# A change to a kernel

A Trainium2 kernel in Tile. Each change is traced through the code before it is run; then its result is given, and at the end why.

## The inputs

From the reference program:

~~~python
D_MODEL = 1024
BATCH = 1
SEQ = 256
DEPTH = 2
N_META = 16
BLOCK = 128
PAD = BLOCK - N_META
ROPE_THETA = 10000.0
NORM_EPS = 1e-6
MASK_VALUE = -1e30
MLA_HEADS = 8
MLA_Q_LORA = 256
MLA_KV_LORA = 128
MLA_NOPE = 64
MLA_ROPE = 32
MLA_V = 64
MLA_QK = MLA_NOPE + MLA_ROPE
SB_HEADS = 8
SB_HEAD_DIM = 64
DIFF_HEADS = 4
DIFF_HEAD_DIM = 64
DIFF_V_DIM = 2 * DIFF_HEAD_DIM
N_BRANCHES = 3
MLA_OUT = MLA_HEADS * MLA_V
SB_OUT = SB_HEADS * SB_HEAD_DIM
DIFF_QK = DIFF_HEADS * 2 * DIFF_HEAD_DIM
DIFF_OUT = DIFF_HEADS * DIFF_V_DIM
BRANCH_WIDTH = MLA_OUT + SB_OUT + DIFF_OUT
D_FF = 4 * D_MODEL
IN_SIZES = (MLA_Q_LORA, MLA_KV_LORA, MLA_ROPE,
            SB_OUT, SB_OUT, SB_OUT,
            DIFF_QK, DIFF_QK, DIFF_OUT,
            N_BRANCHES * D_MODEL)
IN_COLS = sum(IN_SIZES)
MOBA_HEAD_DIM = 128
MOBA_HEADS = D_MODEL // (2 * MOBA_HEAD_DIM)
MOBA_BLOCK = 256
MOBA_TOPK = 3
MOBA_QBLOCK = 32
GLA_DV = 128
GLA_HEADS = D_MODEL // (2 * GLA_DV)
GLA_DK = GLA_DV // 2
def setup_inputs(seed=0):
    out = dict(first_inputs(seed))
    for name, value in second_inputs(seed + 1).items():
        if name != "x":
            out[name + "_2"] = value
    return out
def setup_inputs(seed=0):
    import zlib
    import numpy as np
    out = dict(_drawn_inputs(seed))
    spreads = {}
    factors = {'mla_cq_norm_g': 8.0,
     'mla_ckv_norm_g': 6.136,
     'mla_q_norm_g': 8.0,
     'mla_k_norm_g': 7.693,
     'diff_q_norm_g': 3.447,
     'diff_k_norm_g': 3.57,
     'diff_out_norm_g': 3.11,
     'gate_b': 6.011,
     'rpe_bias_2': 10.772,
     'ev_gk_b_2': 8.0,
     'ev_norm_2': 27.923,
     'od_a_log_2': 3.989,
     'od_norm_2': 34.313}
    for name, (base, spread) in spreads.items():
        noise = np.random.default_rng([zlib.crc32(name.encode()), seed]).standard_normal(out[name].shape)
        drawn = base * np.exp(spread * noise) if base else spread * noise
        out[name] = __import__('jax').numpy.asarray(drawn.astype(out[name].dtype))
    for name, factor in factors.items():
        out[name] = (out[name] * factor).astype(out[name].dtype)
    return out
~~~

## The kernel

This version passes the check below. Parts that the changes do not touch are left out, as marked.

~~~python
import math
from contextlib import ExitStack
import numpy as np
import concourse.bass as bass
import concourse.tile as tile
from concourse import mybir
F32 = mybir.dt.float32
F32R = mybir.dt.float32r
BF16 = mybir.dt.bfloat16
I32 = mybir.dt.int32
AF = mybir.ActivationFunctionType
ALU = mybir.AluOpType
AX = mybir.AxisListType
PSUM = bass.MemoryType.PSUM
MUL, ADD, SUB, MAX = ALU.mult, ALU.add, ALU.subtract, ALU.max
LNEXP, EXPTANH, SILU = "natural_log_exp_and_others", "exp_and_others", "silu_and_others"
TABLED = (AF.Exp, AF.Ln, AF.Tanh, AF.Silu)
D = 1024
KD = 8
T = 272
S = 256
NM = 16
NEG = -1e30
EPS = 1e-6
# ... lines 25 to 34 left out
def constants():
# ... lines 36 to 66 left out
    mm = np.where(kk <= q, f(0), f(NEG))
# ... lines 68 to 70 left out
    ms = np.where(np.arange(16)[:, None] < np.arange(16)[None, :], f(0), f(NEG))
# ... lines 72 to 84 left out
    sq = np.zeros((128, 10, 8), f)
    for p in range(128):
# ... lines 87 to 89 left out
        for ch in range(2):
            sq[p, 4 + ch, 4 * ch + p // 32] = 1
    c["selq"] = sq.reshape(128, 80)
# ... lines 93 to 103 left out
def constants2():
# ... lines 105 to 107 left out
    c["ident"] = np.eye(128, dtype=f)
    c["ones"] = np.ones((128, 128), f)
# ... lines 110 to 152 left out
def masks2():
# ... lines 154 to 157 left out
    c["ident"] = np.eye(128, dtype=f)
    c["ones"] = np.ones((128, 128), f)
# ... lines 160 to 163 left out
def pack(d):
    off, o = {}, 0
    for n, a in d.items():
        off[n] = (o, a.shape[1])
        o += a.shape[1]
# ... lines 169 to 176 left out
def layout2(f, o):
    def t2(a):
        return np.concatenate([colvec(a[l]) for l in range(2)], 1)
    def rows(a, r0, n):
        m = np.zeros((128, a.shape[1]), np.float32)
# ... lines 182 to 216 left out
def prep(i):
# ... lines 218 to 221 left out
    o["xT"] = tok.T.reshape(8, 128, T).transpose(1, 0, 2)
# ... lines 223 to 242 left out
    sm = []
    for l in range(2):
        qg, kg = f["mla_q_norm_g"][l], f["mla_k_norm_g"][l]
        dq, dk = f["diff_q_norm_g"][l], f["diff_k_norm_g"][l]
        lam = np.zeros((128, 4), np.float32)
        lam[:64] = f["diff_lambda"][l].T
        sm += [colvec(f["ln1_g"][l]), colvec(f["mla_cq_norm_g"][l]), colvec(f["mla_ckv_norm_g"][l]),
               np.tile(qg[:64], 2)[:, None], np.tile(qg[64:], 4)[:, None],
               np.tile(kg[:64], 2)[:, None], np.tile(kg[64:], 4)[:, None],
               np.tile(dq, 2)[:, None], np.tile(dk, 2)[:, None],
               lam, f["diff_out_norm_g"][l][:, None], colvec(f["gate_b"][l]), colvec(f["ln2_g"][l])]
    o["small"] = np.concatenate(sm, 1)
# ... lines 255 to 258 left out
SM_NAMES = [("ln1", 8), ("cqg", 2), ("ckvg", 1), ("qng", 1), ("qrg", 1), ("kng", 1), ("krg", 1), ("dqg", 1),
            ("dkg", 1), ("lam", 4), ("dog", 1), ("gb", 24), ("ln2", 8)]
SM_W = sum(n for _, n in SM_NAMES)
class Prog:
    def __init__(self, tc, ap, dbg=None):
        self.tc, self.nc, self.ap, self.dbg = tc, tc.nc, ap, dbg or {}
        self.cur_set, self.in_set = None, []
    def mm(self, out, lhsT, rhs, start=True, stop=True, **k):
        self.nc.tensor.matmul(out, lhsT=lhsT, rhs=rhs, start=start, stop=stop, skip_group_check=True, **k)
    def act(self, out, src, func, **k):
        i = self.nc.scalar.activation(out, src, func, **k).ins
        if func in TABLED and not self.tc.in_control_flow:
            if self.cur_set:
                self.after(i, self.cur_set)
            self.in_set.append(i)
# ... lines 274 to 281 left out
    def split(self, hi, lo, src):
        self.act(hi, src, AF.Copy)
        self.nc.vector.tensor_tensor(lo, src, hi.bitcast(F32), op=SUB)
    def wload(self, src, n):
        nc = self.nc
        raw = self.p_wraw.tile([128, 1024], F32, name="wraw")
        nc.sync.dma_start(out=raw[:, :n], in_=src)
        hi = self.p_whl.tile([128, 1024], F32R, name="whi")
        lo = self.p_whl.tile([128, 1024], F32R, name="wlo")
        self.split(hi[:, :n], lo[:, :n], raw[:, :n])
        return hi, lo
    def lin(self, ps, w, xh, xl, nk, first=True, last=True):
        hi, lo = w
        for k in range(nk):
            c = slice(k * 128, (k + 1) * 128)
            self.mm(ps, hi[:, c], xh(k), first and k == 0, False)
            self.mm(ps, hi[:, c], xl(k), False, False)
            self.mm(ps, lo[:, c], xh(k), False, last and k == nk - 1)
    def rsq(self, out, ps, scale, newton=False, eps=EPS):
        nc = self.nc
        n = [ps.shape[0], ps.shape[1]]
        if not newton:
            self.act(out, ps, AF.Ln, scale=scale, bias=self.eps[:n[0]])
# ... lines 305 to 312 stand in the diff
        nc.vector.tensor_tensor(v, v, y, op=MUL)
        nc.vector.tensor_scalar(v, v, -0.5, 1.5, op0=MUL, op1=ADD)
        nc.vector.tensor_tensor(out, y, v, op=MUL)
    def dump(self, name, tile_ap):
        if name in self.dbg:
            self.nc.gpsimd.dma_start(out=self.ap[name], in_=tile_ap)
    def pool(self, ctx, name, bufs, **k):
        return ctx.enter_context(self.tc.tile_pool(name=name, bufs=bufs, **k))
    def load_consts(self, pool, name, table):
# ... lines 322 to 325 left out
    def load_masks(self, pool, tmp, name, table):
        off, w = pack(table)
        raw = tmp.tile([128, 1024], F32, name="wraw")[:, :w]
        self.nc.scalar.dma_start(out=raw, in_=self.ap[name])
        t = pool.tile([128, w], BF16, name=name)
        self.nc.vector.tensor_copy(t, raw)
        return {n: t[:, o:o + w] for n, (o, w) in off.items()}
    def setup(self, ctx):
        nc, ap = self.nc, self.ap
        self.p_res = self.pool(ctx, "res", 1)
        self.eps = self.p_res.tile([128, 1], F32, name="eps")
        nc.vector.memset(self.eps, EPS)
# ... lines 338 to 345 left out
    def pools1(self, ctx):
        nc, ap = self.nc, self.ap
        P = lambda *a, **k: self.pool(ctx, *a, **k)
# ... lines 349 to 351 left out
        self.p_tmp = P("tmp", 3)
        self.p_tmp3 = P("tmp3", 3)
        self.p_one = P("one", 1)
        self.p_L = P("L", 2)
        self.p_qk = P("qk", 2)
        self.p_v = P("v", 2)
        self.p_P = P("P", 1)
        self.p_g = P("g", 3)
        self.cb = self.p_c.tile([128, D], F32, name="cb")
        nc.scalar.dma_start(out=self.cb, in_=ap["c"].broadcast_to([128, D]))
# ... lines 362 to 365 left out
        self.ps_s = P("pss", 1, space=PSUM)
        self.ps_q = P("psq", 1, space=PSUM)
        self.ps_a = P("psa", 4, space=PSUM)
        nc.sync.dma_start(out=self.xT, in_=ap["xT"])
        sm = self.p_c.tile([128, 2 * SM_W], F32, name="sm")
        nc.scalar.dma_start(out=sm, in_=ap["small"])
        self.c = self.load_consts(self.p_c, "cst", CONST)
        self.sm = []
        off = 0
        for l in range(2):
            d = {}
            for n, w in SM_NAMES:
                d[n] = sm[:, off:off + w]
                off += w
            self.sm.append(d)
        self.identb = self.p_c.tile([128, 128], BF16, name="identb")
        nc.vector.tensor_copy(self.identb, self.c["ident"])
# ... lines 383 to 404 stand in the diff
        for t in range(2):
            ps = self.ps_s.tile([128, 512], F32, name="s")
            for c in range(4):
                nc.tensor.transpose(ps[:, c * 128:(c + 1) * 128], src[:, c, t * 128:(t + 1) * 128], self.c["ident"])
            nc.vector.tensor_copy(v[:, t], ps)
        z = self.meta_bd(src, heads, dv)
        vm = self.p_v.tile([128, 512], F32, name="vm")
        ps = self.ps_s.tile([128, 512], F32, name="s")
        n = heads // groups * NM
        for c in range(4):
            g = c * groups // 4
            nc.tensor.transpose(ps[:n, c * 128:(c + 1) * 128], z[:, c, g * n:(g + 1) * n], self.c["ident"])
        nc.vector.tensor_copy(vm[:n], ps[:n])
        return v, vm
    def meta_bd(self, src, heads, dv):
        nc = self.nc
        z = self.p_one.tile([128, 4, 128], F32, name="zbd")
        nc.gpsimd.memset(z, 0.0)
        per = 128 // dv
        for h in range(heads):
            c, r = h // per, (h % per) * dv
            nc.vector.tensor_copy(z[r:r + dv, c, h * NM:(h + 1) * NM], src[r:r + dv, c, S:T])
        return z
    def block1(self, l):
        nc, c, sm = self.nc, self.c, self.sm[l]
        ap = self.ap
# ... lines 431 to 437 stand in the diff
            ps = self.ps_mm.tile([128, 512], F32, name="mm")[:, :n]
            self.lin(ps, w, lambda k: hh[:, k, :n], lambda k: hl[:, k, :n], KD)
            return ps
        def small_norm(raw, ps_list, g, n, dim):
            ss = self.ps_s.tile([128, 512], F32, name="s")[:, :n]
            m = len(ps_list)
            for j, ps in enumerate(ps_list):
                nc.vector.tensor_copy(raw[:, j, :n], ps)
# ... lines 446 to 455 stand in the diff
        cql = self.p_P.tile([128, 2, T], F32R, name="cql", tag="P1")
# ... lines 457 to 475 stand in the diff
                self.mm(q.k, c["selk"][:rows, j * 8:(j + 1) * 8], sq[:rows], False, False)
            def query(q, ps, j):
                sq = tmp3.tile([128, T], F32, name="sq")[:, :N]
                self.act(sq, ps, AF.Square)
                w = c["selq"][:, (q.sel0 + j) * 8:(q.sel0 + j + 1) * 8]
                for ti, (t0, tn) in enumerate(tiles):
                    self.mm(q.q[:tn, ti * 8:ti * 8 + 8], sq[:, t0:t0 + tn], w, False, False)
# ... lines 483 to 499 stand in the diff
            ps = self.ps_s.tile([128, 512], F32, name="s")[:, :n]
            self.mm(ps, c["r%d" % d], src)
            t = tmp3.tile([128, T], F32, name="rt", tag="f")[:, :n]
            nc.vector.tensor_tensor(t, ps, c["sin%d" % d][:, :n], op=MUL)
            if not isinstance(dst, list):
                nc.vector.tensor_tensor(dst, src, c["cos%d" % d][:, :n], op=MUL)
                nc.vector.tensor_tensor(dst, dst, t, op=ADD)
                return
# ... lines 508 to 520 stand in the diff
        for j in range(8):
            ps = self.ps_mm.tile([128, 512], F32, name="mm")[:, :T]
            self.lin(ps, (wu[0][:, j * 128:], wu[1][:, j * 128:]), lambda k: ckh[:, 0], lambda k: ckl[:, 0], 1)
            if j < 4:
                sa.key(ps, j)
                self.act(kn[:, j], ps, AF.Copy, scale=sm["kng"])
            else:
                nc.vector.tensor_copy(vA[:, j - 4], ps)
        v_a = self.transpose_v(vA, 8, 64, 2)
        qa = one.tile([96, 8, T], F32, name="qa")
        wq = [self.wload(ap["w_uq"][l][:, 3 * j:3 * j + 3].rearrange("p m k c -> p (m k c)"), 768) for j in range(2)]
        for j in range(6):
            hi, lo = wq[j // 3]
            o = (j % 3) * 256
            ps = self.ps_mm.tile([128, 512], F32, name="mm")[:, :N]
            self.lin(ps, (hi[:, o:], lo[:, o:]), lambda k: cqh[:, k, :N], lambda k: cql[:, k, :N], 2)
            sa.query(ps, j)
            if j < 4:
                for i in range(2):
                    p = slice(64 * i, 64 * i + 64)
                    self.act(qa[:64, 2 * j + i, :N], ps[p], AF.Copy, scale=sm["qng"][p])
            else:
                t = tmp3.tile([128, T], F32, name="pre", tag="f")[:, :N]
                self.act(t, ps, AF.Copy, scale=sm["qrg"])
                rope([qa[64:96, 4 * (j - 4) + i, :N] for i in range(4)], t, 32, N)
        rqa = sa.queries(96)
        spread = sa.keys(96)
        ka = one.tile([96, 8, T], F32, name="ka")
        for j in range(4):
            ps = spread(2 * j, 2)
            for i in range(2):
                p = slice(64 * i, 64 * i + 64)
                nc.vector.tensor_tensor(ka[:64, 2 * j + i], kn[p, j], ps[p], op=MUL)
        for j in range(2):
            ps = spread(4 * j, 4)
            for i in range(4):
                p = slice(32 * i, 32 * i + 32)
                nc.vector.tensor_tensor(ka[64:96, 4 * j + i], krr[p], ps[p], op=MUL)
        outh = one.tile([128, 12, T], F32R, name="outh")
        outl = one.tile([128, 12, T], F32R, name="outl")
        def softmax(rq, g, score):
            P, sums = {}, {}
            for ti, (t0, tn) in enumerate(tiles):
                rs4 = rq[:tn, ti, 4 * g:4 * g + 4]
                mx = tmp.tile([128, 4], F32, name="mx")[:tn]
                sums[ti] = s4 = tmp.tile([128, 4], F32, name="sm%d" % ti)[:tn]
                if ti == 2:
                    ps = self.ps_a.tile([128, 512], F32, name="a")[:tn, :64]
                    for h in range(4):
                        score(ps[:, h * NM:(h + 1) * NM], 4 * g + h, t0, tn, S, NM, h == 0, False)
# ... lines 571 to 577 stand in the diff
                    nc.vector.tensor_reduce(s4, e, AX.X, ADD)
                else:
                    P[ti] = self.p_P.tile([128, 4, T], F32, name="P%d" % ti)
                    k0 = 0 if ti == 0 else 128
                    for h in range(4):
                        ps = self.ps_a.tile([128, 512], F32, name="a")[:, :T]
                        score(ps[:, k0:T], 4 * g + h, t0, tn, k0, T - k0, True, False)
                        self.mm(ps[:, t0:t0 + 128], self.identb, self.mb["mcaus"], False, True)
                        nc.vector.tensor_reduce(mx[:, h:h + 1], ps[:, k0:T], AX.X, MAX, negate=True)
                        nc.vector.tensor_tensor(mx[:, h:h + 1], mx[:, h:h + 1], rs4[:, h:h + 1], op=MUL)
                        self.act(P[ti][:, h, k0:T], ps[:, k0:T], AF.Exp, bias=mx[:, h:h + 1],
                                             scale=rs4[:, h:h + 1], accum_out=s4[:, h:h + 1])
                nc.vector.reciprocal(s4, s4)
            return P, sums
        def pv(P, v, g, hg, dv):
            vt, vm = v
            hm = hg * NM
            x1 = self.p_P.tile([128, 4, 128], F32, name="pt1")
            x0 = self.p_P.tile([128, 4, 256], F32, name="pt0")
            xm = self.p_P.tile([64, T], F32, name="ptm")
            ident = c["ident"]
            ps = self.ps_a.tile([128, 512], F32, name="a")
            for j in range(hg):
                nc.tensor.transpose(ps[:, j * 128:(j + 1) * 128], P[0][:, j, 0:128], ident)
            nc.vector.tensor_copy(x1[:, :hg].rearrange("p a b -> p (a b)"), ps[:, :hg * 128])
            for i in range(hg // 2):
                ps = self.ps_a.tile([128, 512], F32, name="a")
                for j in range(4):
                    nc.tensor.transpose(ps[:, j * 128:(j + 1) * 128], P[j % 2][:, i * 2 + j // 2, 128:256], ident)
                self.act(x0[:, i * 2:i * 2 + 2].rearrange("p a b -> p (a b)"), ps, AF.Copy)
            ps = self.ps_a.tile([128, 512], F32, name="a")[:, :T]
            for ti, (t0, tn) in enumerate(tiles):
                src = P[ti][:, 0:hg] if ti == 2 else P[ti][:, 0:hg, S:T]
                m = tmp.tile([128, 64], F32, name="pmeta")[:tn, :hm]
                nc.vector.tensor_copy(m.rearrange("p (h k) -> p h k", h=hg), src)
                nc.tensor.transpose(ps[:hm, t0:t0 + tn], m, ident[:tn, :tn])
            nc.vector.tensor_copy(xm[:hm, :N], ps[:hm, :N])
            for ch in range(2 * g, 2 * g + 2):
                o = self.ps_a.tile([128, 512], F32, name="a")[:, :N]
                for h in range(hg * g, hg * g + hg):
                    if h * dv // 128 != ch:
                        continue
                    r = h * dv % 128
                    cs = slice(h * dv, (h + 1) * dv)
                    self.mm(o[r:r + dv], vm[:hm, cs], xm[:hm, :N], True, False)
                    self.mm(o[r:r + dv, 0:256], vt[:, 1, cs], x0[:, h - hg * g], False, False)
                    self.mm(o[r:r + dv, 0:128], vt[:, 0, cs], x1[:, h - hg * g], False, True)
                yield ch, o
        def attn_mla():
            def score(ps, h, t0, tn, k0, kn_, start, stop):
                self.mm(ps, qa[:, h, t0:t0 + tn], ka[:, h, k0:k0 + kn_], start, stop)
            for g in range(2):
                P, r = softmax(rqa, g, score)
                for h in range(4):
                    for ti in range(2):
                        k0 = 0 if ti == 0 else 128
                        nc.vector.tensor_scalar(P[ti][:, h, k0:T], P[ti][:, h, k0:T], r[ti][:, h:h + 1], None, op0=MUL)
                if not last:
                    nc.vector.tensor_tensor(P[2], P[2], r[2][:, :, None].to_broadcast([16, 4, NM]), op=MUL)
                for ch, o in pv(P, v_a, g, 4, 64):
                    self.split(outh[:, ch, :N], outl[:, ch, :N], o)
        def attn_diff():
            def score(ps, m, t0, tn, k0, kn_, start, stop):
                self.mm(ps, dq[:, m // 2, t0:t0 + tn], self.kpad[:, m, k0:k0 + kn_], start, stop)
            for g in range(2):
                P, r = softmax(rqd, g, score)
                for ti in range(len(tiles)):
                    tn = tiles[ti][1]
                    rr = r[ti].rearrange("p (h j) -> p h j", j=2)
                    nc.vector.tensor_scalar(rr[:, :, 1], rr[:, :, 1], nlam[:tn], None, op0=MUL)
                    k0 = 128 if ti == 1 else 0
                    k1 = NM if ti == 2 else T
                    for h in range(2):
                        w = P[ti][:, h, k0:k1]
                        a = tmp3.tile([128, T], F32, name="dw", tag="f")[:tn, k0:k1]
                        nc.vector.tensor_scalar(a, P[ti][:, 2 * h + 1, k0:k1], r[ti][:, 2 * h + 1:2 * h + 2], None, op0=MUL)
                        nc.vector.scalar_tensor_tensor(w, P[ti][:, 2 * h, k0:k1], r[ti][:, 2 * h:2 * h + 1], a, op0=MUL, op1=ADD)
                for ch, o in pv(P, v_c, g, 2, 128):
                    s2 = tmp3.tile([128, T], F32, name="sq")[:, :N]
                    self.act(s2, o, AF.Square)
                    ss = self.ps_a.tile([128, 512], F32, name="a")[:, :N]
                    self.mm(ss, c["ones"], s2)
                    rs = tmp.tile([128, T], F32, name="rs1", tag="t")[:, :N]
                    self.rsq(rs, ss, 1.0 / 128)
                    of = tmp3.tile([128, T], F32, name="hf", tag="f")[:, :N]
                    nc.vector.scalar_tensor_tensor(of, o, dog, rs, op0=MUL, op1=MUL)
                    self.split(outh[:, 8 + ch, :N], outl[:, 8 + ch, :N], of)
        attn_mla()
# ... lines 666 to 683 stand in the diff
                dst = g if b else acc[:, m, :N]
# ... lines 685 to 699 stand in the diff
            t = tmp3.tile([128, T], F32, name="pre", tag="f")
            self.act(t, ps, AF.Copy, scale=sm["dkg"])
            rope(dk[:, j], t, 64, T)
        rqd = sd.queries(64)
        spread = sd.keys(64)
        for j in range(4):
            ps = spread(2 * j, 2)
            for i in range(2):
                p = slice(64 * i, 64 * i + 64)
# ... lines 709 to 715 stand in the diff
        for j in range(2):
            nc.vector.tensor_tensor(pr[:, j:j + 1], sm["lam"][:64, 2 * j:2 * j + 1], sm["lam"][:64, 2 * j + 1:2 * j + 2], op=MUL)
        ps = self.ps_s.tile([128, 512], F32, name="s")[:, :2]
        self.mm(ps, c["ones"][:64], pr)
        le = tmp.tile([128, 2], F32, name="le")
        self.act(le, ps, AF.Exp)
        nlam = tmp.tile([128, 1], F32, name="nlam")
        nc.vector.tensor_tensor(nlam, le[:, 1:2], le[:, 0:1], op=SUB)
        nc.vector.tensor_scalar(nlam, nlam, -lam_init, None, op0=ADD)
        dog = tmp.tile([128, 1], F32, name="dog")
        nc.vector.tensor_scalar(dog, sm["dog"], 1.0 - lam_init, None, op0=MUL)
# ... lines 727 to 743 stand in the diff
        for h in range(8):
            p = slice(64 * (h % 2), 64 * (h % 2) + 64)
            nc.vector.tensor_copy(kbd[p, h // 2, h * NM:(h + 1) * NM], sk[p, h, S:T])
        zm = self.ps_q.tile([128, 512], F32, name="k")[:, :N]
        for j in range(4):
            self.mm(zm, kbd[:, j], sq[:, j, :N], j == 0, j == 3 and last)
        if not last:
            self.mm(zm[:, S:T], self.identb, self.mb["mmetaT"], False, True)
        def softplus(dst, z):
            t = self.p_L.tile([128, 384], F32, name="spt")[:z.shape[0], :z.shape[1]]
            self.act(t, z, AF.Abs)
            self.act(t, t, AF.Exp, scale=-1.0)
            self.act(t, t, AF.Ln, bias=1.0)
# ... lines 757 to 760 left out
        aT = [self.p_P.tile([128, 2, 384], F32, name="aT%d" % g, tag=tg) for g, tg in enumerate(("P0", "P1", "pt0", "aT"))]
        for h in range(8):
            j = h // 2
            z = self.ps_a.tile([128, 512], F32, name="a")[:, :384]
            self.mm(z[:, 0:128], sk[:, h, 0:128], sq[:, j, 0:128], True, False)
            self.mm(z[:, 0:128], self.identb, self.mb["mstrT"], False, False)
            self.mm(z[:, 128:384], sk[:, h, 128:256], sq[:, j, 0:256], False, False)
# ... lines 768 to 772 left out
            self.act(aT[h // 2][:, h % 2], z, AF.Exp)
# ... lines 774 to 776 left out
        am = tmp.tile([128, T], F32, name="am", tag="t")[:, :N]
        self.act(am, zm, AF.Exp)
        vt, vm = v_b
        for ch in range(4):
            o = self.ps_a.tile([128, 512], F32, name="a")[:, :N]
            for h in (2 * ch, 2 * ch + 1):
                r = 64 * (h % 2)
                cs = slice(h * 64, (h + 1) * 64)
                self.mm(o[r:r + 64], vm[:, cs], am, True, False)
                self.mm(o[r:r + 64, 0:256], vt[:, 1, cs], aT[h // 2][:, h % 2, 128:384], False, False)
                self.mm(o[r:r + 64, 0:128], vt[:, 0, cs], aT[h // 2][:, h % 2, 0:128], False, True)
            self.split(outh[:, 4 + ch, :N], outl[:, 4 + ch, :N], o)
        merge(2)
        merge(1)
        mh = one.tile([128, KD, T], F32R, name="mh", tag="ka")
        ml = one.tile([128, KD, T], F32R, name="ml", tag="hl")
        for m in range(8):
            self.act(mh[:, m, :N], acc[:, m, :N], AF.Copy, scale=-1.0)
            nc.vector.scalar_tensor_tensor(ml[:, m, :N], acc[:, m, :N], -1.0, mh[:, m, :N].bitcast(F32), op0=MUL, op1=SUB)
        for m in range(8):
            w = self.wload(ap["w_out"][l, m].rearrange("p k c -> p (k c)"), 1024)
# ... lines 798 to 815 stand in the diff
            fh = one.tile([128, 12, T], F32R, name="fh", tag="outh")
            fl = one.tile([128, 12, T], F32R, name="fl", tag="outl")
            for m in range(fn):
                w = self.wload(ap["w_ff1"][l, f0 + m].rearrange("p k c -> p (k c)"), 1024)
                ps = self.ps_mm.tile([128, 512], F32, name="mm")[:, :N]
                self.lin(ps, w, lambda k: hh[:, k, :N], lambda k: hl[:, k, :N], KD)
                rl = tmp3.tile([128, T], F32, name="rl", tag="f")[:, :N]
                self.act(rl, ps, AF.Relu)
                r2 = tmp3.tile([128, T], F32, name="hf", tag="f")[:, :N]
                nc.vector.tensor_tensor(r2, rl, rl, op=MUL)
                self.split(fh[:, m, :N], fl[:, m, :N], r2)
                next(ada, None)
            for m in range(8):
                ps = self.ps_mm.tile([128, 512], F32, name="mm")[:, :N]
# ... lines 830 to 834 left out
                f = tmp3.tile([128, T], F32, name="f2", tag="f")[:, :N]
                nc.vector.tensor_tensor(f, ps, ms, op=MUL)
                nc.gpsimd.tensor_tensor(self.xT[:, m, :N], self.xT[:, m, :N], f, op=ADD)
                next(ada, None)
        self.dump("dbg_x%d" % l, self.xT[:, :, :S])
    def ada(self, l):
        nc, m = self.nc, self.modT[l]
        for n in range(0, 48, 2):
            w = self.p_one.tile([128, 2, D], F32, name="aw", tag=("qa", "ka")[n // 2 % 2])
# ... lines 844 to 851 left out
    def pools2(self, ctx, nw):
        P = lambda *a, **k: self.pool(ctx, *a, **k)
        self.p_wraw = P("wraw", nw)
        self.p_whl = P("whl", nw)
        self.p_tmp = P("tmp", 3)
        self.p_tmp3 = P("tmp3", 3)
        self.p_one = P("one", 1)
# ... lines 859 to 864 left out
    def layer_norm(self, t, g, b):
        nc, ones = self.nc, self.c2["ones"]
        ps = self.ps_s.tile([128, 512], F32, name="s")[:, :S]
        for k in range(KD):
            self.mm(ps, ones, t[:, k], k == 0, k == KD - 1)
        ss = self.ps_s.tile([128, 512], F32, name="s")[:, :S]
        for k in range(KD):
            nc.vector.scalar_tensor_tensor(t[:, k], ps, -1.0 / D, t[:, k], op0=MUL, op1=ADD)
            sq = self.p_tmp3.tile([128, T], F32, name="sq")[:, :S]
            self.act(sq, t[:, k], AF.Square)
            self.mm(ss, ones, sq, k == 0, k == KD - 1)
        rs = self.p_tmp.tile([128, T], F32, name="lnr", tag="t")[:, :S]
        self.rsq(rs, ss, 1.0 / D, newton=True, eps=1e-5)
        for k in range(KD):
            nc.vector.scalar_tensor_tensor(t[:, k], t[:, k], g[:, k:k + 1], rs, op0=MUL, op1=MUL)
            self.act(self.x[:, k], t[:, k], AF.Identity, bias=b[:, k:k + 1])
    def halves(self):
        a, b = slice(0, 128), slice(128, 256)
        return ((a, b), (b, a)) if self.rot else ((slice(0, S), slice(0, S)),)
    def mixer_in(self, l):
        nc = self.nc
        hh = self.p_one.tile([128, KD, S], F32R, name="hh", tag="hh")
        hl = self.p_one.tile([128, KD, S], F32R, name="hl", tag="hl")
        m = self.modT[l]
        for k in range(KD):
            h = self.p_tmp3.tile([128, T], F32, name="hf", tag="f")[:, :S]
            for dst, src in self.halves():
                nc.vector.tensor_scalar(h[:, dst], self.x[:, k, src], m[:, 8 + k:9 + k], m[:, k:k + 1], op0=MUL, op1=ADD)
            self.split(hh[:, k], hl[:, k], h)
        def proj(src):
            w = self.wload(src.rearrange("p k c -> p (k c)"), 1024)
            ps = self.ps_mm.tile([128, 512], F32, name="mm")[:, :S]
            self.lin(ps, w, lambda k: hh[:, k], lambda k: hl[:, k], KD)
            return ps
        return proj
    def mixer_out(self, l, w, oh, ol, tag="res"):
        nc = self.nc
        t = self.p_one.tile([128, KD, S], F32, name="res", tag=tag)
# ... lines 903 to 907 left out
            ps = self.ps_mm.tile([128, 512], F32, name="mm")[:, :S]
# ... lines 909 to 911 left out
    def gated_norm(self, o, w, gate, oh, ol):
        nc = self.nc
        sq = self.p_tmp3.tile([128, T], F32, name="sq")[:, :S]
        self.act(sq, o, AF.Square)
        ss = self.ps_s.tile([128, 512], F32, name="s")[:, :S]
        self.mm(ss, self.c2["ones"], sq)
        rs = self.p_tmp.tile([128, T], F32, name="gnr", tag="t")[:, :S]
        self.rsq(rs, ss, 1.0 / 128)
        of = self.p_tmp3.tile([128, T], F32, name="of", tag="f")[:, :S]
        nc.vector.scalar_tensor_tensor(of, o, w, rs, op0=MUL, op1=MUL)
        nc.vector.tensor_tensor(of, of, gate, op=MUL)
        self.split(oh, ol, of)
    def mixer_even(self, l):
        nc, ap, c, sm = self.nc, self.ap, self.c2, self.sm2
        with ExitStack() as ctx:
            self.pools2(ctx, 3)
            P = lambda *a, **k: self.pool(ctx, *a, **k)
            self.ps_mm = P("psmm", 2, space=PSUM)
            self.ps_s = P("pss", 2, space=PSUM)
            self.ps_a = P("psa", 4, space=PSUM)
            one, tmp, tmp3 = self.p_one, self.p_tmp, self.p_tmp3
            p_P = P("P", 2)
            ce = self.load_consts(one, "cste", CONSTE)
            A = lambda: self.ps_a.tile([128, 512], F32, name="a")
            ident = c["ident"]
            ps = A()[:4, :384]
            self.mm(ps, sm["rpe"][:32], ce["rpeoh"][:32])
            row = tmp.tile([4, 384], F32, name="brow")
            nc.vector.tensor_tensor(row, ps, ce["rpemask"][:4], op=ADD)
            scr = P("scr", 1, space=bass.MemoryType.DRAM).tile([4, 384], F32, name="scr")
            nc.scalar.dma_start(out=scr, in_=row)
# ... lines 943 to 947 left out
            proj = self.mixer_in(l)
# ... lines 949 to 951 left out
            for j in range(4):
                self.act(silu[:, j], proj(W[20 + j]), AF.Silu)
# ... lines 954 to 959 left out
            gk = one.tile([128, 2, S], F32, name="gk")
            nc.vector.tensor_copy(glr, proj(W[24])[:16])
            for j in range(2):
                nc.vector.tensor_copy(gq[:, j], proj(W[12 + j]))
            for j in range(2):
                nc.vector.tensor_copy(gk[:, j], proj(W[14 + j]))
            def values(base):
                vT = one.tile([128, 4, S], F32, name="vT")
                v = p_P.tile([128, 2, 512], F32, name="v")
                for j in range(4):
                    self.act(vT[:, j], proj(W[base + j]), AF.Copy)
                for t in range(2):
                    ps = A()
                    for j in range(4):
                        nc.tensor.transpose(ps[:, j * 128:(j + 1) * 128], vT[:, j, t * 128:(t + 1) * 128], ident)
                    nc.vector.tensor_copy(v[:, t], ps)
                return v
            g2 = tmp.tile([128, 2, S], F32, name="g2")
            ps = A()
            for j in range(2):
                self.mm(ps[:, j * S:(j + 1) * S], sm["gkw"][:16, j * 128:(j + 1) * 128], glr)
            u = one.tile([128, 2, S], F32, name="u")
            for j in range(2):
                self.act(u[:, j], ps[:, j * S:(j + 1) * S], AF.Identity, bias=sm["gkb"][:, j:j + 1])
            self.act(g2, u, AF.Abs)
            self.act(g2, g2, AF.Exp, scale=-1.0)
            self.act(g2, g2, AF.Ln, bias=1.0)
            nc.vector.scalar_tensor_tensor(u.rearrange("p a b -> p (a b)"), u.rearrange("p a b -> p (a b)"), 0.0,
                                           g2.rearrange("p a b -> p (a b)"), op0=ALU.min, op1=SUB)
            gN = one.tile([128, 2, S], F32, name="gN")
            ps = A()
            for t in range(2):
                for j in range(2):
                    nc.tensor.transpose(ps[:, t * S + j * 128:t * S + (j + 1) * 128], u[:, j, t * 128:(t + 1) * 128], ident)
# ... lines 994 to 1002 left out
            self.act(flat(eb), bT, AF.Exp)
            self.act(flat(enb), bT, AF.Exp, scale=-1.0)
            ke = one.tile([128, 4, S], F32, name="ke")
            nc.gpsimd.memset(ke, 0.0)
            for h in range(4):
                p = slice(64 * (h % 2), 64 * (h % 2) + 64)
                nc.vector.tensor_tensor(ke[p, h], gk[p, h // 2], enb[p, h // 2], op=MUL)
            self.act(flat(enb), sT, AF.Exp)
            nc.vector.tensor_tensor(flat(gk), flat(gk), flat(enb), op=MUL)
# ... lines 1012 to 1015 left out
            for t in range(2):
                for j in range(2):
                    nc.tensor.transpose(ps[:, t * S + j * 128:t * S + (j + 1) * 128], gk[:, j, t * 128:(t + 1) * 128], ident)
# ... lines 1019 to 1021 left out
            for t in range(2):
                ps = A()
                for h in range(4):
                    ts = slice(t * 128, (t + 1) * 128)
                    self.mm(ps[:, h * 128:(h + 1) * 128], ke[:, h, ts], qe[:, h // 2, ts])
                a = one.tile([128, 4, 128], F32, name="at%d" % t)
                nc.vector.tensor_tensor(a, ps.rearrange("p (h i) -> p h i", h=4),
                                        c["cum"][:, None, :].to_broadcast([128, 4, 128]), op=MUL)
# ... lines 1030 to 1087 left out
    def mixer_odd(self, l):
        nc, ap, c, sm, mb = self.nc, self.ap, self.c2, self.sm2, self.mb2
        with ExitStack() as ctx:
            self.pools2(ctx, 3)
            P = lambda *a, **k: self.pool(ctx, *a, **k)
# ... lines 1093 to 1095 left out
            one, tmp, tmp3 = self.p_one, self.p_tmp, self.p_tmp3
            co = self.load_consts(one, "csto", CONSTO)
            A = lambda: self.ps_a.tile([128, 512], F32, name="a")
            ident = c["ident"]
            W = ap["od_in"]
            proj = self.mixer_in(l)
# ... lines 1102 to 1108 left out
            ss = self.ps_s.tile([128, 512], F32, name="s")[:16, :S]
# ... lines 1110 to 1121 left out
            for n, dst in ((0, qT), (1, kT)):
                for h in range(8):
                    conv(8 * n + h, dst[:, h])
                    sq = tmp3.tile([128, T], F32, name="sq")[:, :S]
# ... lines 1126 to 1304 left out
                    po = self.ps_mm.tile([128, 512], F32, name="mm")[:, :256]
# ... lines 1306 to 1329 left out
    def moe(self, l):
        nc, ap, c, sm, mb = self.nc, self.ap, self.c2, self.sm2, self.mb2
        ident = c["ident"]
        with ExitStack() as ctx:
            P = lambda *a, **k: self.pool(ctx, *a, **k)
# ... lines 1335 to 1341 left out
            with ExitStack() as c1:
# ... lines 1343 to 1365 left out
                hh = p1.tile([128, KD, S], F32R, name="hh")
                hl = p1.tile([128, KD, S], F32R, name="hl")
# ... lines 1368 to 1375 left out
                        ps = self.ps_mm.tile([128, 512], F32, name="mm")[:, :S]
                        self.lin(ps, w, lambda k: hh[:, k], lambda k: hl[:, k], KD)
                        pp.append(ps)
                    s = self.p_tmp3.tile([128, T], F32, name="ss", tag="f")[:, :S]
# ... lines 1380 to 1385 left out
                        ps = self.ps_mm.tile([128, 512], F32, name="mm")[:, :S]
# ... lines 1387 to 1400 left out
    def route(self, l, lg, p, A):
        nc, c, sm, mb = self.nc, self.c2, self.sm2, self.mb2
        v = nc.vector
        ident = c["ident"]
# ... lines 1405 to 1408 left out
        self.act(f2(sc), lg, AF.Tanh, scale=0.5)
# ... lines 1410 to 1418 left out
        B = [128, 2, 8, 8]
# ... lines 1420 to 1446 left out
        ps = A()[:, :128]
# ... lines 1448 to 1451 left out
        v.scalar_tensor_tensor(f2(pp), ps, 1.0, f2(M), op0=ADD, op1=MUL)
        ps, pw = A()[:64, :S], A()[:64, :S]
# ... lines 1454 to 1461 left out
        ps = A()[:64, :2]
# ... lines 1463 to 1470 left out
        ps = A()[:64, :2]
# ... lines 1472 to 1480 left out
        ps = A()[:, :2 * NX]
# ... lines 1482 to 1485 left out
        ps = A()
# ... lines 1487 to 1491 left out
        ps = A()[:1, :32]
# ... lines 1493 to 1498 left out
    def experts(self, l, R, acc, hNh, hNl, p_w, Q):
        nc, ap, c = self.nc, self.ap, self.c2
        ident, identb = c["ident"], self.identb2
# ... lines 1502 to 1510 left out
        def gather(col, n):
            Dm = p_d.tile([128, 2, 4, 64], F32R, name="D")[:, :, :n]
            B = [128, 2, n, 64]
# ... lines 1514 to 1597 left out
    def run(self):
        nc, ap = self.nc, self.ap
        with ExitStack() as ctx:
            self.setup(ctx)
            self.xT = self.p_res.tile([128, KD, T], F32, name="xT")
# ... lines 1603 to 1643 left out
~~~

## The check

Each version is built for the chip and then run in the instruction-level simulator with its race detector on. The run must end, and the outputs must be finite and agree with the reference within bounds. A version can fail by a data race, a semaphore race, a deadlock, NaN or inf, wrong values, a read of memory that it has not written, or a refusal by the build. The simulator fills memory that was never written with NaN and refuses most reads of bytes that still belong to an earlier tile. Tile gives a tile its slot at its first write; tiles of one tag take their slots in the order in which the code first writes them, while other ready work may be reordered; a deadlock over slots is found when the kernel is built.

## Change 1, to the kernel above

~~~diff
--- before.py
+++ after.py
@@ -305,8 +305,14 @@
             self.act(out, out, AF.Exp, scale=-0.5)
             return
         v = self.p_tmp.tile([128, T], F32, name="rs_v", tag="t")[:n[0], :n[1]]
-        y = self.p_tmp.tile([128, T], F32, name="rs_y", tag="t")[:n[0], :n[1]]
-        nc.vector.tensor_scalar(v, ps, scale, eps, op0=MUL, op1=ADD)
+        if isinstance(eps, float):
+            nc.vector.tensor_scalar(v, ps, scale, eps, op0=MUL, op1=ADD)
+        else:
+            nc.vector.scalar_tensor_tensor(v, ps, scale, eps, op0=MUL, op1=ADD)
+        self.rsqrt(out, v)
+    def rsqrt(self, out, v):
+        nc = self.nc
+        y = self.p_tmp.tile([128, T], F32, name="rs_y", tag="t")[:v.shape[0], :v.shape[1]]
         self.act(y, v, AF.Ln)
         self.act(y, y, AF.Exp, scale=-0.5)
         nc.vector.tensor_tensor(v, v, y, op=MUL)
@@ -383,22 +389,22 @@
         self.mb = self.load_masks(self.p_c, self.p_wraw, "masks", MASKS)
         self.kpad = self.p_c.tile([128, 8, T], F32, name="kpad")
         nc.gpsimd.memset(self.kpad, 0.0)
-    def norm_in(self, g, N):
-        nc = self.nc
+    def scaled(self, g, N):
+        nc, one = self.nc, self.p_one
+        hh = one.tile([128, KD, T], F32R, name="hh")
+        hl = one.tile([128, KD, T], F32R, name="hl")
         ss = self.ps_s.tile([128, 512], F32, name="s")[:, :N]
+        for k in range(KD):
+            x, gk = self.xT[:, k, :N], g[:, k:k + 1]
+            self.act(hh[:, k, :N], x, AF.Copy, scale=gk)
+            nc.vector.scalar_tensor_tensor(hl[:, k, :N], x, gk, hh[:, k, :N].bitcast(F32), op0=MUL, op1=SUB)
         for k in range(KD):
             sq = self.p_tmp3.tile([128, T], F32, name="sq")[:, :N]
             self.act(sq, self.xT[:, k, :N], AF.Square)
             self.mm(ss, self.c["ones"], sq, k == 0, k == KD - 1)
-        rs = self.p_one.tile([128, T], F32, name="rs")[:, :N]
-        self.rsq(rs, ss, 1.0 / D, newton=True)
-        hh = self.p_one.tile([128, KD, T], F32R, name="hh")
-        hl = self.p_one.tile([128, KD, T], F32R, name="hl")
-        for k in range(KD):
-            h = self.p_tmp3.tile([128, T], F32, name="hf", tag="f")[:, :N]
-            nc.vector.scalar_tensor_tensor(h, self.xT[:, k, :N], g[:, k:k + 1], rs, op0=MUL, op1=MUL)
-            self.split(hh[:, k, :N], hl[:, k, :N], h)
-        return hh, hl
+        ms = one.tile([128, T], F32, name="ms")[:, :N]
+        nc.vector.tensor_scalar(ms, ss, 1.0 / D, EPS, op0=MUL, op1=ADD)
+        return hh, hl, ms
     def transpose_v(self, src, heads, dv, groups):
         nc = self.nc
         v = self.p_v.tile([128, 2, 512], F32, name="v")
@@ -431,7 +437,18 @@
         last = l == 1
         N = S if last else T
         one, tmp, tmp3 = self.p_one, self.p_tmp, self.p_tmp3
-        hh, hl = self.norm_in(sm["ln1"], T)
+        hh, hl, ms = self.scaled(sm["ln1"], T)
+        epv = one.tile([128, T], F32, name="epv")
+        nc.vector.tensor_scalar(epv, ms, EPS, None, op0=MUL)
+        rs = one.tile([128, T], F32, name="rs")
+        self.rsqrt(rs, ms)
+        ps = self.ps_s.tile([128, 512], F32, name="s")[:, :4]
+        nc.vector.memset(ps, 0.0)
+        for ti, t0 in enumerate((0, 128, 256)):
+            tn = min(128, T - t0)
+            self.mm(ps[:tn, ti:ti + 1], epv[:1, t0:t0 + tn], c["ones"][:1, :1])
+        ept = one.tile([128, 4], F32, name="ept")
+        nc.vector.tensor_copy(ept, ps)
         first = {"cq": 0, "ckv": 2, "kr": 3, "dq": 4, "dk": 8, "sbq": 12, "sbk": 16, "sbv": 20, "dv": 24, "g": 28}
         def proj(what, j, n):
             w = self.wload(ap["w_in"][l, first[what] + j].rearrange("p k c -> p (k c)"), 1024)
@@ -446,10 +463,10 @@
                 sq = tmp3.tile([128, T], F32, name="sq")[:, :n]
                 self.act(sq, ps, AF.Square)
                 self.mm(ss, c["ones"], sq, j == 0, j == m - 1)
-            rs = tmp.tile([128, T], F32, name="rs1", tag="t")[:, :n]
-            self.rsq(rs, ss, 1.0 / dim, newton=True)
+            r = tmp.tile([128, T], F32, name="rs1", tag="t")[:, :n]
+            self.rsq(r, ss, 1.0 / dim, newton=True, eps=epv[:, :n])
             for j in range(m):
-                nc.vector.scalar_tensor_tensor(raw[:, j, :n], raw[:, j, :n], g[:, j:j + 1], rs, op0=MUL, op1=MUL)
+                nc.vector.scalar_tensor_tensor(raw[:, j, :n], raw[:, j, :n], g[:, j:j + 1], r, op0=MUL, op1=MUL)
             return raw
         cq = self.p_P.tile([128, 2, T], F32, name="cq", tag="pt0")
         cqh = self.p_P.tile([128, 2, T], F32R, name="cqh", tag="P0")
@@ -457,19 +474,19 @@
         small_norm(cq, [proj("cq", 0, N), proj("cq", 1, N)], sm["cqg"], N, 256)
         self.split(cqh[:, :, :N], cql[:, :, :N], cq[:, :, :N])
         ckv = self.p_P.tile([128, 1, T], F32, name="ckv", tag="pt1")
-        ckh = self.p_P.tile([128, 1, T], F32R, name="ckh", tag="aT")
-        ckl = self.p_P.tile([128, 1, T], F32R, name="ckl", tag="ptm")
+        ck = self.p_P.tile([128, 2, T], F32R, name="ck", tag="aT")
+        ckh, ckl = ck[:, 0:1], ck[:, 1:2]
         small_norm(ckv, [proj("ckv", 0, T)], sm["ckvg"], T, 128)
         self.split(ckh, ckl, ckv)
         tiles = [(0, 128), (128, 128)] + ([] if last else [(256, 16)])
         class Sums:
-            def __init__(q, sel0):
-                q.ps = self.ps_q.tile([128, 512], F32, name="k")
-                q.k = q.ps[:8, :T]
-                q.q = q.ps[:, 400:424]
-                nc.vector.memset(q.k, 0.0)
-                nc.vector.memset(q.q, 0.0)
+            def __init__(q, bank, sel0, row, scaled):
+                q.row = slice(row, row + 8)
+                q.k = bank[q.row, :T]
+                q.q = bank[:, 400 + 24 * (row > 0):424 + 24 * (row > 0)]
                 q.sel0 = sel0
+                B = [128, 3, 8]
+                q.eps = (ept[:, :3, None].to_broadcast(B), epv[q.row]) if scaled else (EPS, EPS)
             def key(q, ps, j, rows=128):
                 sq = tmp3.tile([128, T], F32, name="sq")
                 self.act(sq[:rows], ps[:rows], AF.Square)
@@ -483,17 +500,23 @@
             def queries(q, dim):
                 o = one.tile([128, 3, 8], F32, name="rq%d" % q.sel0)
                 f = o.rearrange("p a b -> p (a b)")
-                self.rsq(f, q.q, 1.0 / dim, newton=True)
+                v = tmp.tile([128, 3, 8], F32, name="qv")
+                s3 = q.q.rearrange("p (a b) -> p a b", a=3)
+                if q.row.start:
+                    nc.vector.scalar_tensor_tensor(v, s3, 1.0 / dim, q.eps[0], op0=MUL, op1=ADD)
+                else:
+                    nc.vector.tensor_scalar(v, s3, 1.0 / dim, EPS, op0=MUL, op1=ADD)
+                self.rsqrt(f, v.rearrange("p a b -> p (a b)"))
                 nc.vector.tensor_scalar(f, f, dim ** -0.5, None, op0=MUL)
                 return o
             def keys(q, dim):
-                rk = tmp.tile([8, T], F32, name="rk", tag="t")
-                self.rsq(rk, q.k, 1.0 / dim, newton=True)
+                rk = tmp.tile([40, T], F32, name="rk", tag="t")[q.row]
+                self.rsq(rk, q.k, 1.0 / dim, newton=True, eps=q.eps[1])
                 def spread(h, n):
                     ps = self.ps_s.tile([128, 512], F32, name="s")[:, :T]
                     w = 128 // n
                     for i in range(n):
-                        self.mm(ps[w * i:w * i + w], c["ident"][:8, h + i:h + i + 1].to_broadcast([8, w]), rk)
+                        self.mm(ps[w * i:w * i + w], c["ident"][q.row, q.row.start + h + i:q.row.start + h + i + 1].to_broadcast([8, w]), rk)
                     return ps
                 return spread
         def rope(dst, src, d, n):
@@ -508,13 +531,24 @@
             nc.vector.tensor_tensor(src, src, c["cos%d" % d][:, :n], op=MUL)
             for i, o in enumerate(dst):
                 nc.vector.tensor_tensor(o, src[32 * i:32 * i + 32], t[32 * i:32 * i + 32], op=ADD)
-        krr = self.p_P.tile([128, T], F32, name="krr", tag="dk")
-        sa = Sums(0)
-        ps = proj("kr", 0, T)
-        sa.key(ps, 4, 32)
+        krr = self.p_P.tile([128, T], F32, name="krr", tag="ptm")
+        bank = self.ps_q.tile([128, 512], F32, name="k")
+        nc.vector.memset(bank[:40, :T], 0.0)
+        nc.vector.memset(bank[:, 400:448], 0.0)
+        sa = Sums(bank, 0, 0, False)
+        sd = Sums(bank, 6, 32, True)
         t = tmp3.tile([128, T], F32, name="pre", tag="f")
-        self.act(t, ps, AF.Copy, scale=sm["krg"])
+        nc.vector.tensor_tensor(t, proj("kr", 0, T), rs, op=MUL)
+        sa.key(t, 4, 32)
+        nc.vector.tensor_scalar(t, t, sm["krg"], None, op0=MUL)
         rope(krr, t, 32, T)
+        dq = self.p_qk.tile([128, 4, T], F32, name="dq", tag="q")
+        for j in range(4):
+            ps = proj("dq", j, N)
+            sd.query(ps, j)
+            t = tmp3.tile([128, T], F32, name="pre", tag="f")[:, :N]
+            nc.vector.tensor_scalar(t, ps, sm["dqg"], None, op0=MUL)
+            rope(dq[:, j, :N], t, 64, N)
         kn = self.p_P.tile([128, 4, T], F32, name="kn", tag="pt0")
         vA = one.tile([128, 4, T], F32, name="vT")
         wu = self.wload(ap["w_ukv"][l], 1024)
@@ -571,7 +605,7 @@
                     self.mm(ps, self.identb[:tn, :tn], self.mb["mmeta"][:tn], False, True)
                     p3 = ps.rearrange("p (h k) -> p h k", h=4)
                     nc.vector.tensor_reduce(mx, p3, AX.X, MAX)
-                    e = P[ti] = tmp.tile([16, 4, NM], F32, name="P2")
+                    e = P[ti] = self.p_P.tile([16, 4, NM], F32, name="P2")
                     nc.vector.tensor_tensor(e, p3, mx[:, :, None].to_broadcast([tn, 4, NM]), op=SUB)
                     nc.vector.tensor_tensor(e, e, rs4[:, :, None].to_broadcast([tn, 4, NM]), op=MUL)
                     self.act(e, e, AF.Exp)
@@ -666,18 +700,23 @@
         ngb = tmp.tile([128, 24], F32, name="ngb")
         nc.vector.tensor_scalar(ngb, sm["gb"], -1.0, None, op0=MUL)
         acc = one.tile([128, KD, T], F32, name="acc", tag="qa")
+        def gate(b, m):
+            g = self.p_g.tile([128, T], F32, name="g")[:, :N]
+            nc.vector.tensor_tensor(g, proj("g", 3 * m + b, N), rs[:, :N], op=MUL)
+            self.act(g, g, AF.Exp, bias=ngb[:, 8 * b + m:8 * b + m + 1], scale=-1.0)
+            nc.vector.tensor_scalar(g, g, 3e38, 1.0, op0=ALU.min, op1=ADD)
+            y = self.p_g.tile([128, T], F32, name="y")[:, :N]
+            self.act(y, g, AF.Ln)
+            self.act(y, y, AF.Exp, scale=-1.0)
+            nc.vector.tensor_tensor(g, g, y, op=MUL)
+            nc.vector.scalar_tensor_tensor(g, g, 2.0, y, op0=SUB, op1=MUL)
+            return g
         def merge(b):
+            g1 = gate(b, 0)
             for m in range(8):
                 if m % 2 == 0:
                     w = self.wload(ap["w_branch"][l, b, m // 2].rearrange("p m k c -> p (m k c)"), 1024)
-                g = self.p_g.tile([128, T], F32, name="g")[:, :N]
-                self.act(g, proj("g", 3 * m + b, N), AF.Exp, bias=ngb[:, 8 * b + m:8 * b + m + 1], scale=-1.0)
-                nc.vector.tensor_scalar(g, g, 3e38, 1.0, op0=ALU.min, op1=ADD)
-                y = self.p_g.tile([128, T], F32, name="y")[:, :N]
-                self.act(y, g, AF.Ln)
-                self.act(y, y, AF.Exp, scale=-1.0)
-                nc.vector.tensor_tensor(g, g, y, op=MUL)
-                nc.vector.scalar_tensor_tensor(g, g, 2.0, y, op0=SUB, op1=MUL)
+                g, g1 = g1, gate(b, m + 1) if m < 7 else None
                 o = 512 * (m % 2)
                 ps = self.ps_mm.tile([128, 512], F32, name="mm")[:, :N]
                 self.lin(ps, (w[0][:, o:], w[1][:, o:]), lambda k: outh[:, 4 * b + k, :N], lambda k: outl[:, 4 * b + k, :N], 4)
@@ -685,15 +724,7 @@
                 nc.vector.tensor_tensor(dst, g, ps, op=MUL)
                 if b:
                     nc.gpsimd.tensor_tensor(acc[:, m, :N], acc[:, m, :N], g, op=ADD)
-        dq = self.p_qk.tile([128, 4, T], F32, name="dq", tag="q")
         dk = self.p_P.tile([128, 4, T], F32, name="dk", tag="dk")
-        sd = Sums(6)
-        for j in range(4):
-            ps = proj("dq", j, N)
-            sd.query(ps, j)
-            t = tmp3.tile([128, T], F32, name="pre", tag="f")[:, :N]
-            nc.vector.tensor_scalar(t, ps, sm["dqg"], None, op0=MUL)
-            rope(dq[:, j, :N], t, 64, N)
         for j in range(4):
             ps = proj("dk", j, T)
             sd.key(ps, j)
@@ -709,7 +740,7 @@
                 nc.vector.tensor_tensor(self.kpad[p, 2 * j + i], dk[p, j], ps[p], op=MUL)
         vC = one.tile([128, 4, T], F32, name="vT")
         for j in range(4):
-            self.act(vC[:, j], proj("dv", j, T), AF.Copy)
+            nc.vector.tensor_tensor(vC[:, j], proj("dv", j, T), rs, op=MUL)
         v_c = self.transpose_v(vC, 4, 128, 2)
         lam_init = 0.8 - 0.6 * math.exp(-0.3 * l)
         pr = tmp.tile([64, 2], F32, name="lp")
@@ -727,17 +758,17 @@
         attn_diff()
         sq = self.p_qk.tile([128, 4, T], F32, name="sbq", tag="q")
         for j in range(4):
-            self.act(sq[:, j, :N], proj("sbq", j, N), AF.Copy, scale=0.125)
+            nc.vector.scalar_tensor_tensor(sq[:, j, :N], proj("sbq", j, N), 0.125, rs[:, :N], op0=MUL, op1=MUL)
         vB = one.tile([128, 4, T], F32, name="vT")
         for j in range(4):
-            self.act(vB[:, j], proj("sbv", j, T), AF.Copy)
+            nc.vector.tensor_tensor(vB[:, j], proj("sbv", j, T), rs, op=MUL)
         v_b = self.transpose_v(vB, 8, 64, 1)
         merge(0)
         for j in range(4):
             ps = proj("sbk", j, T)
             for i in range(2):
                 p = slice(64 * i, 64 * i + 64)
-                nc.vector.tensor_copy(self.kpad[p, 2 * j + i], ps[p])
+                nc.vector.tensor_tensor(self.kpad[p, 2 * j + i], ps[p], rs[p], op=MUL)
         sk = self.kpad
         kbd = self.p_one.tile([128, 4, 128], F32, name="zbd")
         nc.gpsimd.memset(kbd, 0.0)
@@ -798,18 +829,7 @@
             ps = self.ps_mm.tile([128, 512], F32, name="mm")[:, :N]
             self.lin(ps, w, lambda k: mh[:, k, :N], lambda k: ml[:, k, :N], KD)
             nc.vector.tensor_tensor(self.xT[:, m, :N], self.xT[:, m, :N], ps, op=ADD)
-        hh = one.tile([128, KD, T], F32R, name="hh")
-        hl = one.tile([128, KD, T], F32R, name="hl")
-        ss = self.ps_s.tile([128, 512], F32, name="s")[:, :N]
-        for k in range(KD):
-            x, g = self.xT[:, k, :N], sm["ln2"][:, k:k + 1]
-            self.act(hh[:, k, :N], x, AF.Copy, scale=g)
-            nc.vector.scalar_tensor_tensor(hl[:, k, :N], x, g, hh[:, k, :N].bitcast(F32), op0=MUL, op1=SUB)
-            sq = tmp3.tile([128, T], F32, name="sq")[:, :N]
-            self.act(sq, x, AF.Square)
-            self.mm(ss, c["ones"], sq, k == 0, k == KD - 1)
-        ms = one.tile([128, T], F32, name="rs")[:, :N]
-        nc.vector.tensor_scalar(ms, ss, 1.0 / D, EPS, op0=MUL, op1=ADD)
+        hh, hl, ms = self.scaled(sm["ln2"], N)
         nc.vector.reciprocal(ms, ms)
         ada = self.ada(l)
         for f0, fn in ((0, 12), (12, 12), (24, 8)):
~~~

### Trace

1. Hunks in order.
 - `rsq` / `rsqrt`: splits the Newton tail off; `eps` may now be a tensor. Tag "t" tiles `rs_v`, `rs_y`.
 - `scaled` replaces `norm_in`: `hh`, `hl` hold x·g without the row scale; new tile `ms`.
 - `block1` head: `epv`, `rs`, `ept`, and a bank of `ps_s` with three one-column matmuls.
 - `small_norm`: `eps=epv[:, :n]`, local `r`.
 - `ck` in tag "aT" joins `ckh`/`ckl`; `krr` goes to tag "ptm".
 - `Sums`: both instances in one `ps_q` bank, rows 0:8 and 32:40, columns 400:424 and 424:448.
 - `queries` and `keys`: new eps operands, `qv`, `rk` of 40 rows.
 - The kr and dq projections: rs multiply, dq moved earlier.
 - `P2` from `tmp` to `p_P`.
 - `gate` and `merge`: one gate is computed ahead.
 - dv, sbq, sbv, sbk: multiplied by `rs`. The ln2 part calls `scaled`.

2. `rsq`/`rsqrt`. `v` is written before `y`, as before. With a caller's output in tag "t" (`r`, `rk`), three tiles are live in three slots: v, y, output. The output is written last, and nothing between asks for a fourth. `isinstance(eps, float)` holds for EPS and 1e-5.

3. `scaled`. `ss` is first written in the second loop, k=0 with start, k=7 with stop. `ms = ss/1024 + EPS`, and each partition holds the same row, since the stationary operand is `ones`. `epv = EPS*ms` is read from `ms` before `rsqrt(rs, ms)` overwrites `ms` in place; Tile tracks that write-after-read. All 128 rows and 272 columns of `epv` and `rs` are written, because N is T here.

4. Algebra. With raw projection p, the normed one is p·rs. Its norm is p·rs/sqrt(rs²·mean(p²)+EPS) = p/sqrt(mean(p²)+EPS·ms). `epv` is exactly that term, so cq, ckv, dq and dk need no `rs`. kr is multiplied by `rs` before `sa.key`, and `sa` uses plain EPS because its other inputs are already normalised. dv, sbq, sbk, sbv and g each get `rs`. Consistent.

5. The `ept` block. `ps` is columns 0:4 of a bank, memset to 0. The matmuls use default start=True: ti=0 writes partitions 0:128 column 0, ti=1 writes column 1, and ti=2 has `tn = min(128, 272-256) = 16`, so it writes partitions 0:16 of column 2. Does a later start erase earlier columns? The Trainium skill's PSUM page says start clears written-bits over the bank and quadrants, not data, so columns 0 and 1 survive. Partitions 16:128 of column 2 keep the 0.0 of the memset. So `ept[16:128, 2] == 0`. This value is carried to step 8.

6. Bank sharing in `Sums`. `memset(bank[:40, :T])` and `memset(bank[:, 400:448])` cover both instances. Every key and query matmul passes start False, so adding onto zero and overwriting give the same sum whatever the bits were. `sd.key` writes rows 32:40, M=8, at column tile 32. No start matmul touches this bank until `zm`, which takes the single "k" slot after `sd.keys` has read it. No bits are cleared between the two groups.

7. `keys` for `sd`. `q.k` is PSUM rows 32:40 and `epv[32:40]` is SBUF; `rs_v` starts at partition 0. Do two SBUF inputs begin in different quadrants? The only SBUF tensor input there is `epv`. In `rsqrt`, v and y both start at 0, and only the output `rk` starts at 32. `spread` uses `ident[32:40, 32+h+i]` against `rk` on rows 32:40: row h+i of the eight is selected, operands share row tile 32, and outputs start at 0 and 64. Legal and right.

8. `queries` for `sd`, layer 0. `v = s3/64 + ept` over all 128 partitions and 3×8 columns. For a=0 and a=1 every row has a positive eps. For a=2, `query` writes only `q.q[:tn, 16:24]` with tn=16, so rows 16:128 of `s3` hold the memset 0. By step 5 `ept` is also 0 there. Hence `v = 0*(1/64) + 0 = 0` in rows 16:128 of the last eight columns. What does `rsqrt` do with 0? `self.act(y, v, AF.Ln)` gives -inf, `AF.Exp` with scale -0.5 gives +inf, and `tensor_tensor(v, v, y, op=MUL)` is 0·inf = NaN. The rest carries it into `rqd`, and `tensor_scalar(f, f, dim ** -0.5...)` reads and writes NaN again.

9. Does any line close this? Formerly `rsq` added the scalar EPS to all rows, giving Ln(1e-6), finite. The `sa` branch still does so. The `sd` branch takes the tensor `ept` and has no floor. In layer 1 only two tiles exist; column group 2 of `s3` is all zero, rows 0:16 of `ept` are positive and rows 16:128 are zero, so the NaN occurs again. Consumers: `rs4 = rq[:tn, ti, ...]` takes 16 rows for ti=2, so the NaN rows never enter an output. The damage is therefore non-finite values on the way, certain on every schedule; it matters only if intermediate values are checked. The existing `min` with 3e38 after a gate's Exp hints that overflow to inf was considered survivable in that place, but shows nothing for NaN.

10. Tags. `ck` is 2·272·4 = 2176 bytes in "aT", whose `aT3` is 3072. `krr` is 1088 bytes in "ptm", the size `ckl` had there; its last read is the `ka` loop, ahead of the first `xm`. `dk` keeps its tag to itself. `dq` takes one of two "q" slots, and `sbq` the other. `P2` with one slot: `pv` of group 0 is finished in code order before group 1's softmax writes it, and no tile waits on a later one.

11. Space. New: `epv` and `ms` 1088 bytes each, `ept` 16, `qv` 3×96; freed: `P2` from three slots to one, 512 bytes. Growth is about 2 KiB; the total cannot be formed, as other pool lines are left out.

12. `merge`. `gate(b,0)` comes first, then w, gate 1, use w; gate 2, use w; and so on to m=7, where `g1` is None. At most two `g` tiles are live out of three, and two weight pairs, as before. `rs` lives in its own slot through the layer; the ln2 part now uses `ms`, so it is not overwritten.

13. ln2 `scaled(sm["ln2"], N)` matches the removed loop, and `hl` follows the last read of `ml` in tag "hl". Nothing found.

14. Weighing. Algebra, slots and bank sharing hold. The one fault is step 8: zero plus zero into Ln, then 0·inf, in unused rows of `rqd`, on every schedule. The forecast is that NaN on the way is what stops this version; the remaining chance is that non-finite values in never-consumed rows are tolerated.

Verdict before the run: it produces NaN or inf (chance of passing: 33 in 100).

### Result

The version produced NaN or inf.

~~~text
NonfiniteError: dt.float32@qv_1253_set:[[24, 128], [1, 24]]_acted has 896 nonfinite elements, 29.166666666666668%
~~~

## Trying a fix

Step 8 of the trace found it. In the message, 896 is 112 x 8, the rows 16:128 of the last eight columns of `qv`, and 29.17% of 128 x 24. The repair must give `ept` a positive value in the rows that no matmul fills.

~~~diff
--- before.py
+++ after.py
@@ -449,5 +449,7 @@
             self.mm(ps[:tn, ti:ti + 1], epv[:1, t0:t0 + tn], c["ones"][:1, :1])
         ept = one.tile([128, 4], F32, name="ept")
-        nc.vector.tensor_copy(ept, ps)
+        nc.vector.memset(ept, EPS)
+        nc.vector.tensor_copy(ept[:, :2], ps[:, :2])
+        nc.vector.tensor_copy(ept[:16, 2:3], ps[:16, 2:3])
         first = {"cq": 0, "ckv": 2, "kr": 3, "dq": 4, "dk": 8, "sbq": 12, "sbk": 16, "sbv": 20, "dv": 24, "g": 28}
         def proj(what, j, n):
~~~

Rows 16:128 of the last group now start from EPS, so `Ln`, `Exp` and the two products stay finite. The 16 real rows and both full columns keep their computed terms in both layers. No tile is added, and all three writes of `ept` are Vector instructions that Tile orders. The remaining risk is a fault hidden behind this stop, in the shared bank's keys, the moved tags or the accuracy of the deferred scale. Chance of passing: 85 in 100.

The patched version passed the check.

The run confirms that a positive fill of `ept`'s unused rows ends the non-finite values; it was not run on a chip. The patch removes the non-finite values themselves and gives up no part of the change; no output used the rows that it fills. Its three lines were not run separately. `nc.vector.memset(ps, 0.0)` could now go by the code, since both copies read only what the matmuls write; that was not run. The passing run showed none of the hidden faults that the forecast feared.

## Why change 1 failed

The rule is that of the check: the output of an activation must be finite, in rows that no output of the kernel depends on too. Before the change, `rsq` added the scalar EPS to every row, so an empty row reached `Ln` as a positive number. A tensor epsilon protects only the rows that it fills. By the code only the checker objects: `softmax` reads no unused row, and lanes are separate.

The trace in hindsight. Step 8 decided it, resting on step 5's zero rows of `ept`; both hold.

Step 9 left open whether non-finite values in rows that are never consumed are tolerated; the result settles that in the output of an activation they are not. Its reading of the `min` with 3e38 as a hint was a guess. The trace went on through Exp to NaN.

Steps 11 and 12 lean on pool sizes partly left out; the patched version, with the same lines, supports them for this check.

To carry over. When a scalar epsilon becomes a tensor, check that the sum is still positive in every row the instruction covers, the rows of a short last tile included, before a Ln reads them.
